# A change to a kernel

A Trainium2 kernel in raw Bass. Each change is traced through the code before it is run; then its result is given, and at the end why.

## The inputs

From the reference program:

~~~python
D_MODEL = 1024
BATCH = 1
SEQ = 512
DEPTH = 1
POOL_WINDOWS = (2, 4, 8, 16)
POOL_GROUPS = len(POOL_WINDOWS)
POOL_GROUP_W = 128
POOL_W = POOL_GROUPS * POOL_GROUP_W
N_HEADS = 8
HEAD_DIM = 64
N_KV_GROUPS = 2
HEADS_PER_GROUP = N_HEADS // N_KV_GROUPS
ATTN_W = N_HEADS * HEAD_DIM
KV_W = N_KV_GROUPS * HEAD_DIM
N_KV_SLOTS = 6
N_NSA_BRANCHES = 3
CMP_BLOCK = 32
CMP_STRIDE = 16
CMP_HIDDEN = 128
SEL_BLOCK = 64
N_SELECT = 16
WINDOW = 512
QUERY_CHUNK = 16
ROPE_THETA = 500000.0
ROT_DIM = HEAD_DIM // 4
N_MERGE = 2
D_FF = 2816
CONV_WIDTH = 3
IN_W = POOL_W + ATTN_W + N_KV_SLOTS * KV_W + N_HEADS * N_NSA_BRANCHES + N_MERGE * D_MODEL
RMS_EPS = 1e-6
NEG_INF = -1e30
SEL_FORCE = 1e9
DEPTH_2 = 2
CHUNK = 64
Q_BLOCK = 128
EPS = 1e-6
GLA_HEADS = 4
GLA_DK = 64
GLA_DV = 128
GLA_RANK = 16
GLA_TAU = 16.0
DSA_HEADS = 4
DSA_HD = 128
IDX_HEADS = 8
IDX_HD = 64
TOPK_MAX = 256
DIFF_HEADS = 4
DIFF_HD = 64
BR_W = 512
N_BRANCH = 3
N_IN = int(sum(SIZES))
F32 = jnp.float32
def setup_inputs(seed=0):
    out = dict(first_inputs(seed))
    for name, value in second_inputs(seed + 1).items():
        if name != "x":
            out[name + "_2"] = value
    return out
def setup_inputs(seed=0):
    import zlib
    import numpy as np
    out = dict(_drawn_inputs(seed))
    spreads = {}
    factors = {'q_norm_g': 8.0,
     'k_norm_g': 8.0,
     'conv_b': 8.0,
     'norm_g_2': 2.858,
     'gla_ba_2': 2.958,
     'gla_norm_g_2': 7.579,
     'dsa_qn_g_2': 8.0,
     'dsa_kn_g_2': 8.0,
     'diff_qn_g_2': 8.0,
     'diff_kn_g_2': 8.0,
     'diff_lq1_2': 3.294,
     'diff_lk1_2': 8.0,
     'diff_lk2_2': 8.0}
    for name, (base, spread) in spreads.items():
        noise = np.random.default_rng([zlib.crc32(name.encode()), seed]).standard_normal(out[name].shape)
        drawn = base * np.exp(spread * noise) if base else spread * noise
        out[name] = jnp.asarray(drawn.astype(out[name].dtype))
    for name, factor in factors.items():
        out[name] = (out[name] * factor).astype(out[name].dtype)
    return out
~~~

## The kernel

This version passes the check below. Parts that the changes do not touch are left out, as marked.

~~~python
from contextlib import ExitStack
import numpy as np
import concourse.bass as bass
from concourse import mybir
F32 = mybir.dt.float32
F32R = mybir.dt.float32r
BF16 = mybir.dt.bfloat16
I32 = mybir.dt.int32
ALU = mybir.AluOpType
ACT = mybir.ActivationFunctionType
AX = mybir.AxisListType
P = 128
S = 512
D = 1024
KT = D // P
QT = S // P
# ... lines 17 to 28 left out
LAYERS = 2
CHUNK = 2048
OFF = (0, 128, 384, 768)
STEP = 384
# ... lines 33 to 38 stand in the diff
V_QG, V_KG = 124, 125
V_PE = 128
V_GLA, V_DQ, V_DK, V_CQ, V_CK = 192, 194, 196, 198, 200
V_LAM = 202
V_ROPE = 210
NVEC = 274
# ... lines 45 to 50 left out
NCST = 506
M_ID, M_TRI, M_CH, M_CMP = 0, 128, 256, 384
NMSK = 512
# ... lines 54 to 66 left out
def positions(sections):
    at, c, t = {}, 0, 0
    for name, n, per in sections:
        at[name] = (c, n, t, per)
        c += n
        t += n * per
    return at, c, t
# ... lines 74 to 86 left out
def two_block_kernel(nc, x_in, pos_in, w_in, vec_in, cst_in, msk_in, cmpw_in, small_in, out):
    with ExitStack() as ctx:
        def sb(name, shape, dt):
            return ctx.enter_context(nc.sbuf_tensor(name, shape, dt))
        def sem(name):
            return ctx.enter_context(nc.semaphore(name))
# ... lines 93 to 97 left out
        work = sb("work", [P, 15360], F32)
        vec, cst, msk = sb("vec", [P, NVEC], F32), sb("cst", [P, NCST], F32), sb("msk", [P, NMSK], BF16)
# ... lines 100 to 103 left out
        ps = [ctx.enter_context(nc.psum_tensor(f"ps{i}", [P, S], F32)) for i in range(2)]
        pt = [ctx.enter_context(nc.psum_tensor(f"pt{i}", [P, S], F32)) for i in range(2)]
        po = [ctx.enter_context(nc.psum_tensor(f"po{i}", [P, S], F32)) for i in range(2)]
        def wv(at, *dims):
            n = int(np.prod(dims))
            v = work[:, at:at + n]
# ... lines 110 to 127 left out
        idb = msk[:, M_ID:M_ID + P]
# ... lines 129 to 149 left out
        sc_ready, mx_ready, ex_done = sem("sc_ready"), sem("mx_ready"), sem("ex_done")
# ... lines 151 to 178 left out
        p_ready, x_back, yp_lo, kcd_ready = sem("p_ready"), sem("x_back"), sem("yp_lo"), sem("kcd_ready")
# ... lines 180 to 305 left out
        def act_tiles(act, name, l, evacuate, only=None):
# ... lines 307 to 324 left out
        def dve_next(dve, name, l, after=None):
# ... lines 326 to 345 left out
        def swap_tile(n):
            name, l, at = (("cmp", None, 1), ("up0", None, 3), ("iq", 0, 3), ("iq", 1, 3))[n]
# ... lines 348 to 420 left out
        def act_root(act, n):
            act.wait_ge(ss_done, n + 1)
            nc.scalar.activation(stat[:, 40:44], ps[0][:, 0:QT], ACT.Sqrt, scale=1.0 / D,
                                 bias=con(C_EPS)).then_inc(root_ready, 1)
# ... lines 425 to 461 left out
        pnmx = [nst[:, 64 + 8 * x:72 + 8 * x] for x in range(2)]
        psum_ = [nst[:, 80 + 8 * x:88 + 8 * x] for x in range(2)]
# ... lines 464 to 492 left out
        qr = [[rv(5120 + 1024 * b + 512 * y, 512) for y in range(2)] for b in range(2)]
        kr = [[rv(7168 + 1024 * b + 512 * y, 512) for y in range(2)] for b in range(2)]
# ... lines 495 to 512 left out
        p2_f = [wv(13568 + 512 * b, S) for b in range(2)]
# ... lines 514 to 531 left out
        def attn(s):
            return wv(10240 + EVEN * (s % 2), EVEN)
        def turned_attn(s, kb):
            p = attn(s)[:, P * kb + STEP * kb:]
            return bass.AP(p.tensor, p.offset, [p.ap[0], [STEP, QT - kb], [1, P]])
        def low_no(v):
            l = (v - U1) // 8
            return 4 * (U1 + 4 * l + v - U1 - 8 * l)
# ... lines 540 to 543 left out
        def pe_scores(pe, u, i, q, k, rows, mask):
            w = P * (i + 1)
            if 4 * u + i >= 2:
                pe.wait_ge(ex_done, 4 * u + i - 1)
            bank = ps[i % 2]
            three(bank[:, 0:w], [x[rows, i * P:i * P + P] for x in q], [x[rows, 0:w] for x in k], True, False)
            at, mk = mask(i)
            nc.tensor.matmul(bank[:, at:w], idb, mk, start=False, stop=True).then_inc(sc_ready, 1)
        def dve_max(dve, u, i):
            dve.wait_ge(sc_ready, 4 * u + i + 1)
            nc.vector.tensor_reduce(nmx[u % 2][:, i:i + 1], ps[i % 2][:, 0:P * (i + 1)], AX.X, ALU.max,
                                    negate=True).then_inc(mx_ready, 1)
        def act_exp(act, u, i, dst):
            w = P * (i + 1)
            act.wait_ge(mx_ready, 4 * u + i + 1)
            nc.scalar.activation(dst[:, OFF[i]:OFF[i] + w], ps[i % 2][:, 0:w], ACT.Exp, bias=nmx[u % 2][:, i:i + 1],
                                 accum_out=rsum[u % 2][:, i:i + 1]).then_inc(ex_done, 1)
        def make_diag(diag, factor):
            return nc.vector.tensor_tensor(diag, ident.unsqueeze(1).broadcast_to([P, QT, P]),
# ... lines 563 to 593 stand in the diff
            cols = slice(2 * i0, 2 * i1)
            nc.vector.reciprocal(prcp[:, cols], psum_[s % 2][:, cols])
            dve.drain()
            gate = g_f[:, i0:i1, 3 * t + 1 + b:3 * t + 14 + b:12]
            r = prcp[:, cols].rearrange("p (i g) -> p i g", g=2)
            nc.vector.tensor_tensor(r, r, gate, ALU.mult)
            dve.drain()
            for i in range(i0, i1):
                for g in range(2):
                    piece = p_buf(s, g)[:, OFF[i]:OFF[i] + P * (i + 1)]
                    last = nc.vector.tensor_scalar(piece, piece, prcp[:, 2 * i + g:2 * i + g + 1], None, ALU.mult)
            return last
        def turned(s, g, kb, i):
            return p_buf(s, g)[:, OFF[i] + kb * P:OFF[i] + kb * P + P]
        def pe_turn_pair(pe, s, kb):
            if kb == 0:
                pe.wait_ge(p_ready, s + 1)
            n = 8 * s + 2 * kb
            for g in range(2):
                if n >= 2:
                    pe.wait_ge((pt_hi, pt_lo)[g], n)
                for i in range(kb, QT):
                    last = nc.tensor.transpose(pt[g][:, (i - kb) * P:(i - kb + 1) * P],
                                               p_buf(s, g)[:, OFF[i] + kb * P:OFF[i] + kb * P + P], ident)
# ... lines 618 to 628 left out
        def pe_pv_pair(pe, s, kb):
            t, b, w = s // 2, s % 2, S - P * kb
            if kb == 0 and b == 0:
                if t == 0:
                    pe.wait_ge(kcd_ready, 2)
                    pe.wait_ge(vn_in, 2)
                else:
                    pe.wait_ge(o_out, 2 * t)
            pe.wait_ge(pt_hi, 8 * s + 2 * kb + 2)
            pe.wait_ge(pt_lo, 8 * s + 2 * kb + 2)
            for i in range(kb, QT):
                for g in range(2):
                    at = P * b + 64 * g
                    last = nc.tensor.matmul(po[g][y_rows(g), i * P:i * P + P], v32[:, kb, at:at + 64], turned(s, g, kb, i),
                                            start=(b + kb + i == 0), stop=False)
                    if kb == QT - 1:
                        last.then_inc(pv_done, 1)
            if kb == QT - 1 and b == 1:
                if t == 0:
                    pe.wait_ge(ct_out, 2)
                for g in range(2):
                    rows = slice(32 * t, 32 * t + 32)
                    nc.tensor.matmul(po[g][y_rows(g), :], vc_f[rows, 64 * g:64 * g + 64], ct_f[g][rows, :], start=False,
                                     stop=True).then_inc(o_done, 1)
# ... lines 653 to 674 left out
        def copy_to(dst, func=ACT.Copy, **kw):
# ... lines 676 to 718 left out
        def act_out(act, name, l, dst, norm):
            c0, _, t0, _ = section(name, l)
            par0, slot0 = par_of(name, l)
            for n in range(KT):
                if n < 7:
                    act.wait_ge(mm_done, t0 + n + 1)
                    nc.scalar.activation(dst[:, n, :], pp[(par0 + n) % 2][:, :], ACT.Copy).then_inc(evac, 1)
# ... lines 726 to 752 left out
        U1 = 16
        PAIRS = 8
# ... lines 755 to 776 left out
        def act_tm_tile(act, name, l, n, dst, func=ACT.Copy, convert=True):
# ... lines 778 to 783 left out
            nc.scalar.activation(dst, src, func).then_inc(evac, 1)
# ... lines 785 to 809 left out
        def act_wide(act, name, l, i, dst, func=ACT.Copy):
# ... lines 811 to 814 left out
            nc.scalar.activation(dst, src, func).then_inc(evac, 1)
# ... lines 816 to 833 left out
        def act_t(act, n, dst, bank, gain):
            act.wait_ge(t_done, n + 1)
            nc.scalar.activation(dst, bank[:, :], ACT.Copy, scale=gain).then_inc(t_hi, 1)
# ... lines 837 to 840 left out
        def pe_turn(pe, v, kb, src):
            if kb == 0:
                pe.wait_ge(p_ready, v - U1 + PAIRS + 1)
            pe.wait_ge(pt_lo, low_no(v) + kb - 1)
            for i in range(kb, QT):
                last = nc.tensor.transpose(pt[kb % 2][:, (i - kb) * P:(i - kb + 1) * P],
                                           src[:, OFF[i] + kb * P:OFF[i] + kb * P + P], ident)
            last.then_inc(tr_done, 1)
        def pe_turn_attn(pe, v, s, kb):
            if kb == 0:
                pe.wait_ge(p_ready, v - U1 + PAIRS + 1)
            pe.wait_ge(pt_hi, 4 * v + kb - 1)
            for i in range(kb, QT):
                last = nc.tensor.transpose(pt[kb % 2][:, (i - kb) * P:(i - kb + 1) * P],
                                           attn(s)[:, STEP * i + kb * P:STEP * i + kb * P + P], ident)
# ... lines 856 to 860 left out
        def pe_pv_tm(pe, v, s, kb, bank):
            pe.wait_ge(pt_hi, 4 * v + kb + 1)
            for i in range(kb, QT):
                last = nc.tensor.matmul(bank[:, i * P:i * P + P], attn(s)[:, STEP * i + kb * P:STEP * i + kb * P + P],
# ... lines 865 to 867 left out
        def dot_bank(p, g):
            return (ps, pt)[p % 2][g]
        def pe_dots(pe, l, p):
# ... lines 871 to 876 left out
            for x, y in ((0, 0), (0, 1), (1, 0)):
                for g in range(2):
                    rows = y_rows(g)
                    last = nc.tensor.matmul(dot_bank(p, g)[:, 0:w], iqr[x][rows, hp, i * P:i * P + P], ikr[y][rows, 0:w],
# ... lines 881 to 904 left out
        def dve_topk(dve, i):
# ... lines 906 to 912 left out
                dve.drain()
                nc.vector.match_replace(sc, m8, sc, TAKEN)
            dve.drain()
# ... lines 916 to 947 stand in the diff
            nc.vector.scalar_tensor_tensor(out=c[:, 1:2], in0=c[:, 0:1], scalar=nlam[:, l:l + 1],
                                           in1=sums[:, 2 * i:2 * i + 1], op0=ALU.mult, op1=ALU.mult)
            dve.drain()
            p1 = attn(s)[:, STEP * i:STEP * i + w]
            last = nc.vector.scalar_tensor_tensor(out=p1, in0=p2_f[i % 2][:, 0:w], scalar=c[:, 1:2], in1=p1, op0=ALU.mult,
                                                  op1=ALU.add)
            if i == QT - 1:
                last.then_inc(p_ready, 1)
                nc.vector.reciprocal(r1[s % 2], sums.rearrange("p (i g) -> p i g", g=2)[:, :, 0])
        def dve_scale_row(dve, u, s, i):
            w = P * (i + 1)
            dve.wait_ge(ex_done, 4 * u + i + 1)
# ... lines 960 to 962 left out
            piece = p_of(P_DSA, s % 2)[:, OFF[i]:OFF[i] + w]
            last = nc.vector.tensor_scalar(piece, piece, r, None, ALU.mult)
            if i == QT - 1:
                last.then_inc(p_ready, 1)
        def dve_sums(dve, base, parts, sq, ss):
            for h in range(4):
                dve.wait_ge(ln_sq, base + h + 1)
                last = nc.vector.tensor_reduce(ss[:, parts * 4 * h:parts * 4 * h + 4 * parts],
                                               sq(h).rearrange("p (a d) -> p a d", a=4 * parts), AX.X, ALU.add)
# ... lines 972 to 981 left out
        D_BANKS = (po[0], po[1], ps[0], ps[1])
        def pe_layer(pe, l):
# ... lines 984 to 1006 left out
            tb, v0, u0 = T_LAYER * l, U1 + 8 * l, U1 + 12 * l
# ... lines 1008 to 1012 left out
            for s in range(4 + 1):
                if s < 4:
                    pe.wait_ge(t_lo, tb + 2 * s + 2)
                for i in range(QT):
                    if s < 4:
                        if s == 0 and i >= 1:
                            pe.wait_ge(sel_ready, 3 * l + i)
                        pe_scores(pe, u0 + s, i, qr[s % 2], kr[s % 2], slice(0, P), selected)
# ... lines 1021 to 1048 left out
            pe_t(pe, ps[0], cq_tm[:, 0, :])
            pe_t(pe, ps[1], ck_tm[:, 0, :])
            for p in range(6, 8):
                pe_wide(pe, "cz", l, p)
            for s in range(4 + 1):
                if s < 4:
# ... lines 1055 to 1061 stand in the diff
                    if s >= 2 and i == 0:
                        pe_pv_tm(pe, v0 + s - 2, s - 2, 3, po[s % 2])
                    if s >= 1 and i >= 1:
                        if i == 1:
# ... lines 1066 to 1112 left out
            for c in range(8 + 1):
                for past in (c - 2, c - 1) if c >= 2 and c % 2 == 0 else ():
# ... lines 1115 to 1118 left out
                    for hd in range(4):
                        rows, at = y_rows(hd % 2), P * (hd // 2)
                        bank = D_BANKS[2 * (past % 2) + hd % 2]
                        last = nc.tensor.matmul(bank[:, at:at + P], gq_f[rows, hd // 2, P * i:P * i + P],
                                                st_f[past % 2][rows, hd // 2, :],
                                                start=True, stop=True)
                    last.then_inc(gla_o, 1)
                if c < 8:
                    i = c // 2
                    if c % 2 == 0:
                        for hd in range(4):
                            for b in range(2):
                                rows = y_rows(b)
                                last = nc.tensor.matmul(pt[b][y_rows(hd % 2), P * (hd // 2):P * (hd // 2) + P],
                                                        kd_f[rows, i, 64 * hd:64 * hd + 64],
                                                        gv_f[rows, i, P * hd:P * hd + P], start=True, stop=True)
# ... lines 1135 to 1147 left out
        def act_layer(act, l):
# ... lines 1149 to 1196 left out
            nc.scalar.activation(ln_root[:, 0:32], ln_ss[:, 0:32], ACT.Sqrt, scale=1.0 / P,
                                 bias=con(C_EPS)).then_inc(ln_rt, 1)
            act_tiles(act, "bgate", l, copy_to(merged, ACT.Sigmoid))
            tb, v0, u0 = T_LAYER * l, U1 + 8 * l, U1 + 12 * l
            c0, _, t0, _ = section("bz", l)
            par0, slot0 = par_of("bz", l)
            for n in range(4):
                if n == 3:
                    act_t(act, tb, qr[0][0], po[0], col(V_DQ + l))
                    act_t(act, tb + 1, kr[0][0], po[1], col(V_DK + l))
# ... lines 1207 to 1210 left out
            for s in range(4 + 1):
                for i in range(QT):
# ... lines 1213 to 1220 left out
                    if s < 3 and i == 1:
                        act_t(act, tb + 2 * s + 2, qr[(s + 1) % 2][0], po[s % 2], col(V_DQ + l))
                    if s < 3 and i == 2:
                        act_t(act, tb + 2 * s + 3, kr[(s + 1) % 2][0], po[s % 2], col(V_DK + l))
# ... lines 1225 to 1247 left out
            nc.scalar.activation(ln_root, ln_ss, ACT.Sqrt, scale=1.0 / 64, bias=con(C_EPS)).then_inc(ln_rt, 1)
# ... lines 1249 to 1252 left out
            act_t(act, tb, qr[0][0], ps[0], col(V_CQ + l))
            act_t(act, tb + 1, kr[0][0], ps[1], col(V_CK + l))
# ... lines 1255 to 1257 left out
            par0, slot0 = par_of("cgate", l)
            for s in range(4 + 1):
                for i in range(QT):
# ... lines 1261 to 1267 stand in the diff
                        act_turned_attn(act, v0 + s - 1, s - 1, i)
                    if s < 3 and i == 1:
                        act_t(act, tb + 2 * s + 2, qr[(s + 1) % 2][0], po[s % 2], col(V_CQ + l))
                    if s < 3 and i == 2:
                        act_t(act, tb + 2 * s + 3, kr[(s + 1) % 2][0], po[s % 2], col(V_CK + l))
# ... lines 1273 to 1283 left out
            nc.scalar.activation(ln_root[:, 0:16], ln_ss[:, 0:16], ACT.Sqrt, scale=1.0 / P,
                                 bias=con(C_EPS)).then_inc(ln_rt, 1)
# ... lines 1286 to 1300 left out
            nc.scalar.activation(za, za, ACT.Exp, scale=-1.0)
            act.drain()
            nc.scalar.activation(za, za, ACT.Ln, bias=con(C_ONES1)).then_inc(g_exp, 1)
            act_tiles(act, "gq", l, copy_to(gq_f, scale=0.125))
            act.wait_ge(suf_done, l + 1)
            for x in range(2):
                nc.scalar.activation(za_f[:, 2 * x:2 * x + 2, :].rearrange("p a b -> p (a b)"), pt[x][:, :], ACT.Exp)
            nc.scalar.activation(dec_f, po[0][:, 0:16].rearrange("p (a b) -> p a b", a=2), ACT.Exp)
            act.drain().then_inc(decayed, 1)
            act_branch(act, "cbr", l, POST_BR(l, 1), br2_f)
            for c in range(8 + 1):
# ... lines 1312 to 1315 left out
                for past in (c - 2, c - 1) if c >= 2 and c % 2 == 0 else ():
                    i, rows = past // 2, y_rows(past % 2)
                    act.wait_ge(gla_o, 8 * l + past + 1)
                    for g in range(2):
                        bank = D_BANKS[2 * (past % 2) + g]
                        dst = a_f[rows, i, :].rearrange("p (h g d) -> p h g d", h=2, g=2)[:, :, g, :]
                        last = nc.scalar.activation(dst, bank[rows, 0:256].rearrange("p (h d) -> p h d", h=2), ACT.Copy)
# ... lines 1323 to 1329 left out
            nc.scalar.activation(ln_root[:, 0:16], ln_ss[:, 0:16], ACT.Sqrt, scale=1.0 / P,
                                 bias=con(C_EPS)).then_inc(ln_rt, 1)
# ... lines 1332 to 1377 left out
        def dve_layer(dve, l):
# ... lines 1379 to 1392 left out
            nc.vector.tensor_tensor(ik_f, ik_f, ps[1][:, :], ALU.mult).then_inc(ik_scaled, 1)
# ... lines 1394 to 1422 left out
            tb, v0, u0 = T_LAYER * l, U1 + 8 * l, U1 + 12 * l
            dve_t(dve, tb, qr[0], po[0], col(V_DQ + l))
            dve_t(dve, tb + 1, kr[0], po[1], col(V_DK + l))
            c0, slot0 = section("cq", l)[0], par_of("cq", l)[1]
            for s in range(4 + 1):
                for i in range(QT):
# ... lines 1429 to 1438 left out
                    if s < 3 and i == 1:
                        dve_t(dve, tb + 2 * s + 2, qr[(s + 1) % 2], po[s % 2], col(V_DQ + l))
                    if s < 3 and i == 2:
                        dve_t(dve, tb + 2 * s + 3, kr[(s + 1) % 2], po[s % 2], col(V_DK + l))
# ... lines 1443 to 1451 left out
            def key_sums(j):
                if j < 4:
                    dve.wait_ge(ln_sq, 16 * l + 12 + j + 1)
                    nc.vector.tensor_reduce(ln_ss[:, 32 + 8 * j:40 + 8 * j], sq_c(4 + j).rearrange("p (a d) -> p a d", a=8),
                                            AX.X, ALU.add)
# ... lines 1457 to 1467 left out
            tb, v0 = tb + 8, v0 + 4
            dve_t(dve, tb, qr[0], ps[0], col(V_CQ + l))
            dve_t(dve, tb + 1, kr[0], ps[1], col(V_CK + l))
# ... lines 1471 to 1484 stand in the diff
                        dve_t(dve, tb + 2 * s + 2, qr[(s + 1) % 2], po[s % 2], col(V_CQ + l))
                    if s < 3 and i == 2:
                        dve_t(dve, tb + 2 * s + 3, kr[(s + 1) % 2], po[s % 2], col(V_CK + l))
# ... lines 1488 to 1567 left out
        def dve_y_dsa(dve, l, s):
            dve.wait_ge(pv_done, U1 + 8 * l + s + 1)
            nc.vector.tensor_tensor(z_b[:, s, :], po[s % 2][:, :], z_b[:, s, :], ALU.mult).then_inc(y_ready, 1)
        def dve_o_diff(dve, l, s):
            dve.wait_ge(pv_done, U1 + 8 * l + 4 + s + 1)
# ... lines 1573 to 1634 left out
        def _(pe):
# ... lines 1636 to 1661 left out
            for x in range(16):
                for kv in range(2):
                    last = nc.tensor.matmul(ps[kv][hid_rows(kv), 0:P], blk_f[kv][:, x, :], w1_f[:, 16 * kv + x, :],
# ... lines 1665 to 1688 left out
            for t in range(4):
                bank = (pt[0], pt[1], ps[0], ps[1])[t]
# ... lines 1691 to 1714 left out
            pe.wait_ge(kcd_ready, 1)
            pe.wait_ge(q_out, 4)
            for i in range(QT):
# ... lines 1718 to 1721 left out
                seen = msk[:, M_CMP + 32 * i:M_CMP + 32 * i + 32].unsqueeze(1).broadcast_to([P, 8, 32])
                last = nc.tensor.matmul(bank, idb, seen, start=False, stop=(i % 2 == 1))
# ... lines 1724 to 1731 left out
            for s in range(PAIRS + 1):
                if s < PAIRS and s % 2 == 0:
                    pe.wait_ge(ring_in, s // 2 + 1)
                for i in range(QT):
                    if s == PAIRS - 2 and i >= 1:
                        pe.wait_ge(pool_out, i)
# ... lines 1738 to 1747 stand in the diff
                        pe_turn_pair(pe, s - 1, i)
                    if s < PAIRS:
                        pe_tile_part(pe, "mg", None, 2 * s + i // 2, 2 * (i % 2) + 1, 4)
                    else:
                        pe_branch(pe, "merge1", None, lambda k: yp, lambda k, x: pe.wait_ge(yp_lo, 4), [0], [i])
                    if s == PAIRS - 2:
# ... lines 1754 to 1771 stand in the diff
                  late=(MW_X[0:4], MW_X[4:8]))
            for j in range(4):
                pe_raw(pe, 1, "up0", None, j, j)
# ... lines 1775 to 1781 left out
        def _(act):
# ... lines 1783 to 1827 left out
            nc.scalar.activation(lam[:, 4:8], pt[1][:, 0:4], ACT.Exp).then_inc(lam_exp, 1)
# ... lines 1829 to 1837 left out
            for kv in range(2):
                act.wait_ge(hid_done, kv + 1)
                nc.scalar.activation(hid_s[hid_rows(kv), :], ps[kv][hid_rows(kv), 0:P], ACT.Silu).then_inc(hid_silu, 1)
            act.dma_start(poolw, small_in[:, 0:4 * P].rearrange("p (g n) -> p g n", g=4)).then_inc(poolw_in, 16)
            act.wait_ge(tm_summed, 4)
            nc.scalar.activation(hroot[:, 0:32], hss[:, 0:32], ACT.Sqrt, scale=1.0 / 64,
                                 bias=con(C_EPS)).then_inc(tm_root, 1)
# ... lines 1845 to 1864 left out
            nc.scalar.activation(hroot[:, 32:50], hss[:, 32:50], ACT.Sqrt, scale=1.0 / 64,
                                 bias=con(C_EPS)).then_inc(tm_root, 1)
            c0, _, t0, _ = section("vsw")
            par0, slot0 = par_of("vsw", None)
            for n in range(4):
                act_tm_tile(act, "vsw", None, n, v_f[:, n, :])
                if n == 1:
                    for t in range(4):
                        act.wait_ge(tq_done, t + 1)
                        nc.scalar.activation(q_f[:, t, :], (pt[0], pt[1], ps[0], ps[1])[t][:, :], ACT.Copy,
                                             scale=col(V_QG)).then_inc(q_out, 1)
            for b in range(2):
                act.wait_ge(tk_done, b + 1)
                nc.scalar.activation(kr[b][0], po[b][:, :], ACT.Copy, scale=col(V_KG + 1 + b)).then_inc(tk_hi, 1)
# ... lines 1879 to 1882 left out
            last.then_inc(kcd_ready, 1)
# ... lines 1884 to 1886 left out
            nc.scalar.activation(g_f.rearrange("p a b -> p (a b)"), po[0][:, 0:96], ACT.Sigmoid).then_inc(kcd_ready, 1)
            cp = cp_f.rearrange("p i g m -> p (i g m)")
            for x in range(2):
                act.wait_ge(cs_sub, x + 1)
                nc.scalar.activation(cp[:, 512 * x:512 * x + 512], cp[:, 512 * x:512 * x + 512],
                                     ACT.Exp).then_inc(cs_exp, 1)
# ... lines 1893 to 1899 left out
                nc.scalar.activation(br_f[:, tt % 2, :], bank[:, :], ACT.Copy).then_inc(evac, 1)
            for s in range(PAIRS + 1):
                for i in range(QT):
# ... lines 1903 to 1909 stand in the diff
                        for x in range(2, 4):
                            nc.scalar.activation(yp[0][:, x, :], u_f[:, x, :], ACT.Copy).then_inc(yp_hi, 1)
                    if s < PAIRS and i % 2 == 1 and (s, i) != (PAIRS - 1, 3) or s == PAIRS and i == 0:
                        m = 2 * s + i // 2 if s < PAIRS else 15
                        act.wait_ge(mm_done, t0 + m + 1)
                        if m == 15:
                            act.wait_ge(pv_done, 2 * PAIRS - 2)
# ... lines 1917 to 1919 left out
                    if s == PAIRS - 2:
                        act.wait_ge(pool_mm, i + 1)
                        nc.scalar.activation(u_f[:, i, :], ps[i % 2][:, :], ACT.Copy, scale=col(V_PSCALE + i)
                                             ).then_inc(pool_out, 1)
                    if s == PAIRS and i == 0:
                        nc.scalar.activation(wv(4096, 4 * S), wv(4096, 4 * S), ACT.Sigmoid)
                    if s == PAIRS and i >= 1:
                        merge1_tile(i - 1)
                    if s == PAIRS and i == 2:
                        act_next(act, "mg", None, c0 + 7, (slot0 + 7) % 2)
                if s < PAIRS - 1:
# ... lines 1931 to 1945 left out
            for k in range(1, n):
                for m in range(4):
                    tt = 4 * k + m
                    if tt in (4, 6):
                        at = 6144 if tt == 4 else 7424
                        nc.scalar.activation(wv(at, 2 * S), wv(at, 2 * S), ACT.Sigmoid)
# ... lines 1952 to 2045 left out
        def dve_window(dve, g, w, span=1, end=None):
            at = 6 if g < 2 else 4
            src, bufs = u_f[:, g, :], [xT[:, at, :], xT[:, at + 1, :]]
            cur = {1: src, 4: bufs[1], 16: bufs[1]}[span]
            while span < (w if end is None else end):
                dst = bufs[0] if cur is not bufs[0] else bufs[1]
# ... lines 2052 to 2064 left out
        def _(dve):
# ... lines 2066 to 2134 left out
            for x in range(4):
                lo_g, hi_g = col(V_ROPE + ROT * x, 8), col(V_ROPE + ROT * x + 8, 8)
                for y, (table, gain) in enumerate(((cos_t, lo_g), (sin_t, hi_g), (cos_t, hi_g), (sin_t, lo_g))):
                    if x == 0 or x >= 2:
                        dst = rope_t[(0, 3, 1, 2)[x]][y]
                    else:
                        dst = rope_t[3][y]
                    if x == 1:
                        nc.vector.tensor_tensor(dst, table[:, 4, :], gain, ALU.mult)
                    else:
                        nc.vector.tensor_tensor(dst, table[:, 0:4, :], gain.unsqueeze(1).broadcast_to([P, 4, 8]),
# ... lines 2146 to 2155 left out
            for i in range(QT):
                dve.wait_ge(tm_squared, i + 1)
                nc.vector.tensor_reduce(hss[:, 8 * i:8 * i + 8], tm_sq[i % 2].rearrange("p (h d) -> p h d", d=64), AX.X,
# ... lines 2159 to 2171 left out
            for x in range(2):
                dve.wait_ge(tm_squared, 5 + x)
                nc.vector.tensor_reduce(hss[:, 32 + 8 * x:40 + 8 * x], tm_sq[x].rearrange("p (h d) -> p h d", d=64), AX.X,
                                        ALU.add).then_inc(tm_summed, 1)
            dve.wait_ge(tm_squared, 7)
            nc.vector.tensor_reduce(hss[0:N_CMP, 48:50], kc_sq[0:N_CMP, :].rearrange("p (h d) -> p h d", d=64), AX.X,
# ... lines 2178 to 2193 left out
            for b in range(2):
                dve.wait_ge(tk_hi, b + 1)
                nc.vector.scalar_tensor_tensor(out=kr[b][1], in0=po[b][:, :], scalar=col(V_KG + 1 + b),
                                               in1=kr[b][0].bitcast(F32), op0=ALU.mult,
                                               op1=ALU.subtract).then_inc(kr_ready, 1)
            cp = wv(T, 32, 32)
            for x in range(2):
# ... lines 2201 to 2203 left out
                nc.vector.tensor_reduce(mx, c3, AX.X, ALU.max)
# ... lines 2205 to 2208 left out
            c0, n, t0, per = section("mg")
            _, slot0 = par_of("mg", None)
            for s in range(PAIRS + 1):
                for i in range(QT):
# ... lines 2213 to 2223 stand in the diff
                            dve_conv(dve, c0 + s + 1, (slot0 + s - 1) % 2)
                    if s == 0 and i == 1:
                        dve_cmp_scale(dve, cp)
                    if s == 1 and i == 1:
# ... lines 2228 to 2231 left out
                        dve_window(dve, 3, 16, 1, 4)
                    if s == 2 and i == 3:
                        dve_window(dve, 3, 16, 4, 16)
                    if s == 3 and i == 1:
# ... lines 2236 to 2242 stand in the diff
                        dve.wait_ge(yp_hi, x - 1)
                        nc.vector.tensor_tensor(yp[1][:, x, :], u_f[:, x, :], yp[0][:, x, :].bitcast(F32),
                                                ALU.subtract).then_inc(yp_lo, 1)
            dve_conv(dve, c0 + 9, (slot0 + 9) % 2)
# ... lines 2247 to 2260 left out
            for r in range(3):
# ... lines 2262 to 2267 left out
                for k in range(ROUNDS[r]):
                    if r == 0 and k < 2:
                        dve.wait_ge(evac, t0 + 2 * k + 2)
                        for raw in (gp_f, vl_f):
                            nc.vector.tensor_tensor(raw[:, k, :], raw[:, k, :], ps[1][:, :], ALU.mult)
# ... lines 2273 to 2301 left out
        def _(pool):
# ... lines 2303 to 2309 left out
            nc.gpsimd.tensor_copy(msk[:, :], wv(T + 2048, NMSK)).then_inc(msk_done, 1)
            pool.wait_ge(evac, section("vsw")[2] + 4)
            pool.wait_ge(q_out, 1)
            split_pool(pool, qr[0], q_f[:, 0, :]).then_inc(ring_in, 1)
            pool.wait_ge(tm_fin, 4)
            nc.gpsimd.tensor_copy(v32, v_f).then_inc(vn_in, 2)
            def q_parts(t):
                if t >= 2:
                    pool.wait_ge(ex_done, 16 * (t - 1))
                pool.wait_ge(q_out, t + 1)
                split_pool(pool, qr[t % 2], q_f[:, t, :]).then_inc(ring_in, 1)
            for t in range(1, 4):
                q_parts(t)
            pool.wait_ge(ex_done, 8 * (PAIRS - 1))
# ... lines 2324 to 2371 left out
def _stream(a):
# ... lines 2373 to 2381 left out
    def rows(m):
# ... lines 2383 to 2487 left out
def kernel(**inputs):
# ... lines 2489 to 2491 left out
    cst, msk = _constants()
# ... lines 2493 to 2517 left out
~~~

## The check

Each version is built for the chip and then run in the instruction-level simulator with its race detector on. The run must end, and the outputs must be finite and agree with the reference within bounds. A version can fail by a data race, a semaphore race, a deadlock, NaN or inf, wrong values, a read of memory that it has not written, or a refusal by the build. The simulator fills memory that was never written with NaN and refuses most reads of bytes that still belong to an earlier tile.

## Change 1, to the kernel above

~~~diff
--- before.py
+++ after.py
@@ -33,6 +33,7 @@
 EVEN = 13 * P
 TRI = 1280
 KOFF = (0, 512, 896, 1152)
+SC_AT = (0, 128, 0, 0)
 V_MIX, V_FFN, V_N2 = 0, 8, 16
 V_CONVB, V_CONVW = 32, 54
 V_PSCALE = 120
@@ -563,31 +564,43 @@
                                            factor.unsqueeze(2).broadcast_to([P, QT, P]), ALU.mult)
         def p_buf(s, g):
             return wv(P1 + TRI * (2 * (s % 2) + g), TRI)
+        def rows_in(s, u):
+            return ((0, 1), (), (2,), (3,))[u] if s == 0 else ((0, 1), (2,), (3,), ())[u]
         def pe_score_pair(pe, s, i):
-            t, b, w, n = s // 2, s % 2, P * (i + 1), 8 * s + 2 * i
-            if n >= 2:
+            t, b, w, n, at = s // 2, s % 2, P * (i + 1), 8 * s + 2 * i, SC_AT[i]
+            if n >= 2 and i != 1:
                 pe.wait_ge(ex_done, n)
             for x, y in ((0, 0), (0, 1), (1, 0)):
                 for g in range(2):
                     rows = y_rows(g)
-                    nc.tensor.matmul(ps[g][:, 0:w], qr[t % 2][x][rows, i * P:i * P + P], kr[b][y][rows, 0:w],
-                                     start=(x + y == 0), stop=False)
+                    nc.tensor.matmul(ps[g][:, at:at + w], qr[t % 2][x][rows, i * P:i * P + P], kr[b][y][rows, 0:w],
+                                     start=(x + y == 0 and i != 1), stop=False)
+        def pe_mask_pair(rows, at_mask):
             for g in range(2):
-                nc.tensor.matmul(ps[g][:, i * P:w], idb, msk[:, M_TRI:M_TRI + P], start=False,
-                                 stop=True).then_inc(sc_ready, 1)
-        def dve_max_pair(dve, s, i):
+                for i in rows:
+                    at = SC_AT[i] + i * P
+                    last = nc.tensor.matmul(ps[g][:, at:at + P], idb, msk[:, at_mask:at_mask + P], start=False,
+                                            stop=(i == rows[-1]))
+                last.then_inc(sc_ready, len(rows))
+        def bank_no(i, g):
+            return 2 * g + 2 if i < 2 else 2 * i + g + 1
+        def ex_no(i, g):
+            return 2 * g + i + 1 if i < 2 else 2 * i + g + 1
+        def dve_max_pair(dve, n, s, rows):
             for g in range(2):
-                dve.wait_ge(sc_ready, 8 * s + 2 * i + g + 1)
-                nc.vector.tensor_reduce(pnmx[s % 2][:, 2 * i + g:2 * i + g + 1], ps[g][:, 0:P * (i + 1)], AX.X, ALU.max,
-                                        negate=True).then_inc(mx_ready, 1)
-        def act_exp_pair(act, s, i):
-            w = P * (i + 1)
+                dve.wait_ge(sc_ready, n + bank_no(rows[0], g))
+                for i in rows:
+                    last = nc.vector.tensor_reduce(pnmx[s % 2][:, 2 * i + g:2 * i + g + 1],
+                                                   ps[g][:, SC_AT[i]:SC_AT[i] + P * (i + 1)], AX.X, ALU.max, negate=True)
+                last.then_inc(mx_ready, len(rows))
+        def act_exp_pair(act, s, rows):
             for g in range(2):
-                c = 2 * i + g
-                act.wait_ge(mx_ready, 8 * s + c + 1)
-                nc.scalar.activation(p_buf(s, g)[:, OFF[i]:OFF[i] + w], ps[g][:, 0:w], ACT.Exp,
-                                     bias=pnmx[s % 2][:, c:c + 1],
-                                     accum_out=psum_[s % 2][:, c:c + 1]).then_inc(ex_done, 1)
+                act.wait_ge(mx_ready, 8 * s + bank_no(rows[0], g))
+                for i in rows:
+                    w, c = P * (i + 1), 2 * i + g
+                    nc.scalar.activation(p_buf(s, g)[:, OFF[i]:OFF[i] + w], ps[g][:, SC_AT[i]:SC_AT[i] + w], ACT.Exp,
+                                         bias=pnmx[s % 2][:, c:c + 1],
+                                         accum_out=psum_[s % 2][:, c:c + 1]).then_inc(ex_done, 1)
         def dve_scale_pair(dve, s, i0, i1):
             t, b = s // 2, s % 2
             dve.wait_ge(ex_done, 8 * s + 2 * i1)
@@ -916,32 +929,26 @@
             nc.vector.tensor_scalar(selm[:, OFF[i]:OFF[i] + w], sc, TAKEN, NEG, ALU.is_gt,
                                     ALU.mult).then_inc(sel_ready, 1)
         def pe_score_diff(pe, l, s, i):
-            n, w = 4 * (U1 + 12 * l + 4) + 8 * s + 2 * i, P * (i + 1)
-            pe.wait_ge(ex_done, n)
+            n, w, at = 4 * (U1 + 12 * l + 4) + 8 * s + 2 * i, P * (i + 1), SC_AT[i]
+            if i != 1:
+                pe.wait_ge(ex_done, n)
             for x, y in ((0, 0), (0, 1), (1, 0)):
                 for g in range(2):
                     rows = y_rows(g)
-                    nc.tensor.matmul(ps[g][:, 0:w], qr[s % 2][x][rows, i * P:i * P + P], kr[s % 2][y][rows, 0:w],
-                                     start=(x + y == 0), stop=False)
+                    nc.tensor.matmul(ps[g][:, at:at + w], qr[s % 2][x][rows, i * P:i * P + P], kr[s % 2][y][rows, 0:w],
+                                     start=(x + y == 0 and i != 1), stop=False)
+        def act_exp_diff(act, l, s, rows):
+            n = 4 * (U1 + 12 * l + 4) + 8 * s
             for g in range(2):
-                nc.tensor.matmul(ps[g][:, i * P:w], idb, msk[:, M_CH:M_CH + P], start=False,
-                                 stop=True).then_inc(sc_ready, 1)
-        def dve_max_diff(dve, l, s, i):
-            n = 4 * (U1 + 12 * l + 4) + 8 * s + 2 * i
-            for g in range(2):
-                dve.wait_ge(sc_ready, n + g + 1)
-                nc.vector.tensor_reduce(pnmx[s % 2][:, 2 * i + g:2 * i + g + 1], ps[g][:, 0:P * (i + 1)], AX.X, ALU.max,
-                                        negate=True).then_inc(mx_ready, 1)
-        def act_exp_diff(act, l, s, i):
-            n, w = 4 * (U1 + 12 * l + 4) + 8 * s + 2 * i, P * (i + 1)
-            for g, dst in enumerate((attn(s)[:, STEP * i:STEP * i + w], p2_f[i % 2][:, 0:w])):
-                c = 2 * i + g
-                act.wait_ge(mx_ready, n + g + 1)
-                nc.scalar.activation(dst, ps[g][:, 0:w], ACT.Exp, bias=pnmx[s % 2][:, c:c + 1],
-                                     accum_out=psum_[s % 2][:, c:c + 1]).then_inc(ex_done, 1)
+                act.wait_ge(mx_ready, n + bank_no(rows[0], g))
+                for i in rows:
+                    w, c = P * (i + 1), 2 * i + g
+                    dst = p2_f[i % 2][:, 0:w] if g else attn(s)[:, STEP * i:STEP * i + w]
+                    nc.scalar.activation(dst, ps[g][:, SC_AT[i]:SC_AT[i] + w], ACT.Exp, bias=pnmx[s % 2][:, c:c + 1],
+                                         accum_out=psum_[s % 2][:, c:c + 1]).then_inc(ex_done, 1)
         def dve_combine(dve, l, s, i):
             w = P * (i + 1)
-            dve.wait_ge(ex_done, 4 * (U1 + 12 * l + 4) + 8 * s + 2 * i + 2)
+            dve.wait_ge(ex_done, 4 * (U1 + 12 * l + 4) + 8 * s + ex_no(i, 1))
             sums, c = psum_[s % 2], prcp[:, 2 * i:2 * i + 2]
             nc.vector.reciprocal(c[:, 0:1], sums[:, 2 * i + 1:2 * i + 2])
             dve.drain()
@@ -1055,7 +1062,10 @@
                     pe.wait_ge(t_lo, tb + 2 * s + 2)
                 for i in range(QT):
                     if s < 4:
-                        pe_score_diff(pe, l, s, i)
+                        for row in rows_in(s, i):
+                            pe_score_diff(pe, l, s, row)
+                        if rows_in(s, i):
+                            pe_mask_pair(rows_in(s, i), M_CH)
                         pe_tile_part(pe, "cgate", l, 2 * s + i // 2, 2 * (i % 2), 4)
                     else:
                         pe_tm_tile(pe, "gk", l, i, 0, 4)
@@ -1261,7 +1271,8 @@
                     if s < 4:
                         if i == 0 and s >= 2:
                             act.wait_ge(tr_done, 4 * (v0 + s - 2) + 4)
-                        act_exp_diff(act, l, s, i)
+                        if rows_in(s, i):
+                            act_exp_diff(act, l, s, rows_in(s, i))
                         if s == 0 and i == 0:
                             act_after_second(act, "cz", l)
                     if s >= 1:
@@ -1471,14 +1482,21 @@
             for s in range(4 + 1):
                 for i in range(QT):
                     if s < 4:
-                        dve_max_diff(dve, l, s, i)
+                        if s == 1 and i == 0:
+                            dve_combine(dve, l, 0, 3)
+                        if i == 1:
+                            dve_combine(dve, l, s, 0)
+                        if rows_in(s, i):
+                            dve_max_pair(dve, 4 * (U1 + 12 * l + 4) + 8 * s, s, rows_in(s, i))
                         if s == 0 and i == 0:
                             cz = section("cz", l)[0] + 1
                             dve_conv(dve, cz + 2, cz % 2)
-                    if s < 4 and i >= 1:
-                        dve_combine(dve, l, s, i - 1)
-                    if s >= 1 and i == 0:
-                        dve_combine(dve, l, s - 1, 3)
+                        if i == 1:
+                            dve_combine(dve, l, s, 1)
+                        if i == (3 if s == 0 else 2):
+                            dve_combine(dve, l, s, 2)
+                        if s > 0 and i == 3:
+                            dve_combine(dve, l, s, 3)
                     if s >= 2 and i == 0:
                         dve_o_diff(dve, l, s - 2)
                     if s < 3 and i == 1:
@@ -1738,10 +1756,11 @@
                     if s == PAIRS - 1 and i == 0:
                         pe.wait_ge(pool_out, 4)
                     if s < PAIRS:
-                        pe_score_pair(pe, s, i)
+                        for row in rows_in(s, i):
+                            pe_score_pair(pe, s, row)
+                        if rows_in(s, i):
+                            pe_mask_pair(rows_in(s, i), M_TRI)
                         pe_tile_part(pe, "mg", None, 2 * s + i // 2, 2 * (i % 2), 4)
-                    if s >= 2 and i == 0:
-                        pe_pv_pair(pe, s - 2, 3)
                     if s >= 1:
                         if s == 1 and i == 0:
                             pe.wait_ge(ct_out, 2)
@@ -1754,18 +1773,18 @@
                         pe.wait_ge(pool_in, i + 1)
                         if i == 0:
                             pe.wait_ge(poolw_in, 16)
-                        pe.wait_ge(ex_done, 8 * s + 2 * i + 2)
+                        pe.wait_ge(ex_done, 8 * s + min(2 * i + 4, 8))
                         nc.tensor.matmul(ps[i % 2][:, :], poolw[:, i, :], u_f[:, i, :], start=True,
                                          stop=True).then_inc(pool_mm, 1)
-                    if s >= 1 and i >= 1:
-                        pe_pv_pair(pe, s - 1, i - 1)
+                if s >= 1:
+                    for kb in range(QT):
+                        pe_pv_pair(pe, s - 1, kb)
                 if s == 0:
                     pe.wait_ge(cs_p, 1)
                     for g in range(2):
                         for i in range(QT):
                             last = nc.tensor.transpose(pt[g][:, i * P:i * P + P], cp_f[:, i, g, :], ident)
                         last.then_inc(ct_done, 1)
-            pe_pv_pair(pe, PAIRS - 1, 3)
             pe_branch(pe, "merge1", None, lambda k: yp if k < 2 else yn,
                       lambda k, x: pe.wait_ge(yp_lo if k < 2 else y_lo, x + 1), range(1, 4))
             pe_fm(pe, "wout", None, mw, KT, 256, lambda x: pe.wait_ge(m_lo, x - 3) if x >= 4 else pe.wait_ge(m_lo2, x + 1),
@@ -1903,7 +1922,8 @@
                     if s < PAIRS:
                         if i == 0 and s >= 2:
                             act.wait_ge(tr_done, 8 * (s - 2) + 8)
-                        act_exp_pair(act, s, i)
+                        if rows_in(s, i):
+                            act_exp_pair(act, s, rows_in(s, i))
                     if s >= 1:
                         act_pt_pair(act, s - 1, i)
                     if s == PAIRS - 1 and i == 3:
@@ -2213,11 +2233,16 @@
                     if s < PAIRS:
                         if i == 0 and s >= 2:
                             dve.wait_ge(ex_done, 8 * (s - 1))
-                        dve_max_pair(dve, s, i)
-                        if s == 0 and i == 1:
-                            dve.wait_ge(kcd_ready, 2)
-                        if i >= 1:
-                            dve_scale_pair(dve, s, i - 1, i)
+                        if rows_in(s, i):
+                            dve_max_pair(dve, 8 * s, s, rows_in(s, i))
+                        if i == 1:
+                            if s == 0:
+                                dve.wait_ge(kcd_ready, 2)
+                            dve_scale_pair(dve, s, 0, 2)
+                        if i == (3 if s == 0 else 2):
+                            dve_scale_pair(dve, s, 2, 3)
+                        if s > 0 and i == 3:
+                            dve_scale_pair(dve, s, 3, 4).then_inc(p_ready, 1)
                     if s >= 1:
                         dve_pt_pair(dve, s - 1, i)
                         if i == 0 and s < PAIRS:
@@ -2236,7 +2261,7 @@
                         dve_window(dve, 3, 16, 16)
                     if s == PAIRS and i >= 2:
                         gated_add(dve, section("merge1")[2], True, mg_f[i - 2], br_f, i - 2, i % 2, mg_f[i - 2])
-                if s < PAIRS:
+                if s == 0:
                     dve_scale_pair(dve, s, 3, 4).then_inc(p_ready, 1)
                 if s == PAIRS - 1:
                     for x in range(2, 4):
~~~

### Trace

1. Hunks in order.
- New constant `SC_AT = (0, 128, 0, 0)`.
- `rows_in` groups rows. `pe_score_pair` places row 1 at columns 128:384 of `ps[g]` with no start flag and no wait. `pe_mask_pair`, `bank_no`, `ex_no`, and regrouped `dve_max_pair` and `act_exp_pair` touch `sc_ready`, `mx_ready`, `ex_done`, `pnmx`, `psum_` and `p_buf`.
- `pe_score_diff`, `act_exp_diff` and `dve_combine` get the same treatment, with `attn(s)` and `p2_f`.
- The diff loops on PE, ACT and DVE call by `rows_in`; the combines move.
- The PE pair loop adopts groups, the pool matmul waits for `8 * s + min(2 * i + 4, 8)`, and all PV work of pair s-1 moves to the end of trip s.
- The ACT and DVE pair loops follow. Scaling becomes (0,2), (2,3), (3,4), and `p_ready` moves to i=3 for s>0.

2. Counts. Rows (0,1) make `last.then_inc(sc_ready, len(rows))` give 2 after g=0 and 4 after g=1. Rows 2 and 3 give 5, 6, 7, 8. `bank_no` gives 2, 4, then 5, 6, then 7, 8. `mx_ready` climbs identically. `ex_done` rises by one per exp in the order g0r0, g0r1, g1r0, g1r1, which is 1 to 4; `ex_no(0,1)`=3 and `ex_no(1,1)`=4 agree. Totals stay 8 per s, so the bases `8 * s` and `4 * (U1 + 12 * l + 4) + 8 * s` hold. An increment of 2 from an engine instruction also stands in `then_inc(vn_in, 2)`, which was in the version that built.

3. Does row 1 without start add onto stale sums? Row 0's first matmul in `ps[g]` has start true and runs earlier on PE. The Trainium skill's PSUM page says such a matmul clears the bits of the whole 2 KiB bank on its quadrants, here all four. Row 1's first matmul at 128:384 finds clear bits and overwrites; its other two add. The masks land at 0:128 and 256:384, the diagonal blocks of width 128. Row 1 ends at column 384, inside 512. Rows 2 and 3 start afresh at column 0.

4. Bank conflicts. Row 1 drops its wait, but row 0's `ex_done` wait of 8s precedes it on PE. Row 2 waits for 8s+4, when all four exps have ended; row 3 waits for 8s+6. DVE reads `ps[0]` while PE masks `ps[1]`, a different bank. ACT takes `ps[0]` only after both reductions there, since the increment sits on the second and DVE finishes in order. For s=0 of the pairs, row 0 has no wait, as before; the earlier users of `ps` stand partly in left-out lines. In the diff phase at s=0, `t_lo` of `tb + 2` precedes the first score and covers the reads of `ps[0]` and `ps[1]`.

5. Pool matmul at s=6. At i=0 it waits for 52, and rows 0 and 1 make 48+4. At i=1 it waits for 54, met by row 2; at i=2 for 56, met by row 3; at i=3 for 56. `pool_out` of i guards the next row's write, and `pool_out` of 4 guards s=7. The new value covers both rows.

6. Pair scaling. For s=0, DVE runs max(0,1) at i=0, scale(0,2) at i=1 after ex 4, max 2 at i=2, then max 3 and scale(2,3) at i=3, and scale(3,4) after the loop. For s=3, max 2 and scale(0,2) fall at i=1, max 3 and scale(2,3) at i=2, and scale(3,4) at i=3 with `p_ready` 4. For s=7, `p_ready` reaches 8; the tail is now `if s == 0`, so there is no double increment. The two-row gate slice takes columns 3t+1+b and 3t+13+b, shape [P,2,2], matching `r`. The largest stop, 24, fits the 96 values over four rows.

7. Can `p_buf` be overwritten under a PV read? Exp of s writes the buffer of s-2. All PV of s-2 is issued at the end of trip s-1, ahead of the scores of s on PE. PE completes matmuls in order, and `sc_ready` to `mx_ready` to exp carries that order. Those PV matmuls also waited for `pt_hi` and `pt_lo`, so the turned writes of both engines precede the exp. The new order is stronger than the old one.

8. PV deadlock. kb=3 at the end of trip s needs `pt_hi` and `pt_lo` of 8s, made at ACT and DVE step 3. DVE step 3 first waits for ex 8s+8, and ACT does row 3 at step 2. PE step 2 has scored it already. `turn_pair(s-1,3)` needs the copies of DVE step 2, which wait for row 2 only. ACT's `pv_done` of 14 at s=8 is met by the end of trip 7. `o_done` now comes no later than before, and the PV that waits for `o_out` comes later. Left-out consumers of `o_done` cannot be read. PV of pair 7 moves behind merge1's parts; the printed wait for 14 concerns pair 6. Whether some unseen writer reuses the rows of pair 7 cannot be settled.

9. Two `p2_f` buffers, the tightest reuse. Exp row 2 refills `p2_f[0]`, and `dve_combine(s,0)` stands before max 2 at i=1. Exp row 3 refills `p2_f[1]`; combine(s,1) runs at i=1 and max 3 at i=2. At s+1 rows 0 and 1 refill both; combines 2 and 3 of s run at i=2 and i=3. For s=0 the trip differs: combine 0 and 1 at i=1, max 2 at i=2, max 3 and combine 2 at i=3, then `dve_combine(dve, l, 0, 3)` before the maxima of s=1. Each `mx_ready` therefore follows the needed read, and no combine is missing or repeated.

10. `attn(s)` still has PV kb=3 of s-2 after the first scores of s. It reads row 3, columns 1536:1664. Exp rows 0 and 1 touch 0:128 and 384:640, whose PV (kb 0, 1) was issued in trip s-1. Row 3 is rewritten only after its scores at step 2, behind that PV. At s=0 row 1 writes `p2_f[1]` and `attn(0)` one step earlier than before; older tenants of those bytes are in left-out lines.

11. Diff waits. DVE step 1 needs exps of ACT step 0, step 2 those of step 1, and step 3 row 3 of step 2. `dve_t` at i=1 and 2 follows the maxima, so ACT reaches its `act_t` and no cycle closes. `r1[s % 2]` is written at (s,3); `dve_o_diff(s-2)` stands at (s,0), ahead of it. `psum_` and `pnmx` of parity s are refilled after combine(s-2,3) and the exps it waited for.

12. Weighing. No printed line yields a fault. The riskiest new access is row 1's startless write to `ps[g][:, 128:384]`, closed by row 0's start and wait just ahead on PE. Next comes the refill of `p2_f`, closed by combine before max. What remains is unseen tenants of bytes whose write moved one step earlier, or whose read moved later at pair 7. The forecast is a pass.

Verdict before the run: it passes the check (chance of passing: 82 in 100).

### Result

The version passed the check.

## Why change 1 passed

A near version failed with a data race:

~~~text
RaceCondition: Single-core race (core 0)
READ(work) without proper synchronization with prior op WRITE(work) which is Activation instruction #710, but this READ is only synchronized with Activation instructions through #704.
Prior Instruction I-11338 : ACT Activation out=[dt.float32@work_set+14080:[[15360, 128], [1, 256]], dt.float32@nst_set+91:[[240, 128], [1, 1]]] in=[dt.float32@ps1_set+128:[[512, 128], [1, 256]], dt.float32@nst_set+75:[[240, 128], [1, 1]], 1, 0] func=ActivationFunctionType.Exp  update:S[ex_done]++1
[cut]
~~~

From that version to this one:

~~~diff
--- before.py
+++ after.py
@@ -1483,4 +1483,6 @@
                 for i in range(QT):
                     if s < 4:
+                        if s == 1 and i == 0:
+                            dve_combine(dve, l, 0, 3)
                         if i == 1:
                             dve_combine(dve, l, s, 0)
@@ -1496,6 +1498,4 @@
                         if s > 0 and i == 3:
                             dve_combine(dve, l, s, 3)
-                    if s == 1 and i == 0:
-                        dve_combine(dve, l, 0, 3)
                     if s >= 2 and i == 0:
                         dve_o_diff(dve, l, s - 2)
~~~

The tightest place is the two-buffer reuse of `p2_f`. At `s=0` row 3 sits in `p2_f[1]`, and its combine is carried into trip `s=1`. There `rows_in(1, 0)` is `(0, 1)`, so row 1 refills that same `p2_f[1]`. The passing version issues `if s == 1 and i == 0: dve_combine(dve, l, 0, 3)` before `dve_max_pair`. The `mx_ready` increment that releases the exp therefore comes from a later Vector instruction than the combine's read.

In the near version the call stood after the maxima. Its message names a write at `work_set+14080`, which is 13568 + 512, or `p2_f[1]`. The source is `ps1_set+128` with width 256 (`SC_AT[1]`, row 1, g=1). The bias `nst_set+75` is `pnmx[1]` column 3, and the accumulator `nst_set+91` is `psum_[1]` column 3, so s is odd and s=1 fits. The READ is not named in the printed part. The repair moves only `dve_combine(dve, l, 0, 3)`, and that call's one read of `p2_f[1]` is `in0=p2_f[i % 2][:, 0:w]`. That combine waits only for `8 * s + ex_no(i, 1)` with s=0, i=3: offset 8, which precedes the exps of s=1. The deciding rule comes from the code: a buffer's last read must precede the increment that releases its next writer.

The trace in hindsight. The forecast was right. Step 9 decided it: it names `dve_combine(dve, l, 0, 3)` "before the maxima of s=1", the very order that the near version broke.

Step 8 is false in "which wait for row 2 only": for s>0, DVE step 2 also runs the maxima of row 3, which wait for `sc_ready` 8s+7 and 8s+8. PE step 2 issues those scores before its turn, so no cycle follows.

Step 11 is false for s=0 in "is written at (s,3)": `r1[0]` is then written at (1,0), still before its use at (2,0). Its opening sentence on the diff waits also holds only for s>0. At s=0 ACT step 1 makes no exps, DVE step 2 waits for none, DVE step 3 needs row 2 of ACT step 2, and row 3 of ACT step 3 is first awaited at (1,0). No cycle follows there either.

Steps 4, 8 and 10 left earlier users of `ps`, consumers of `o_done` and older tenants of `p2_f[1]` to left-out lines; the pass settles these for the checker only, and a chip run is not run.

To carry over. When rows are regrouped so that one reduction releases several exps, check for each double buffer that the combine carried over from the previous trip is issued before the maxima whose `mx_ready` lets its slot be refilled, especially where the first trip has a different schedule.
